# Two-layer attention trunk with top-k, dilated, stick-breaking and forgetting heads

A Trainium2 kernel in Tile, and a series of changes to it. Each change is traced through the code, then its result is given.

The kernel keeps 256 rows of width 2048 in `xs`, transposes them into `xh` in `feed`, and applies the row norms after projection through `rstd`. `project` streams weight pieces through `raw`, `whi` and `wlo` and sums 16 `kt` steps into two PSUM tiles, one for each half of the rows. The first layer runs six dilated heads and ten heads whose keys are the top 64 by `score`; the second runs eight stick-breaking heads and eight heads with a forget bias. Each head's result is transposed into `yh`, and `out_project` adds the output projection to `xs`. The scalar engine does activations and most copies, the vector engine most of the elementwise arithmetic; the order comes from the dependencies tracked on each tile and from the slots of each tag.

## The inputs

The reference program's inputs, by name, type and shape:

~~~text
x: float32 [1, 256, 2048]
norm0: float32 [2048]
w_in0: float32 [2048, 6992]
w_out0: float32 [2048, 2048]
norm1: float32 [2048]
w_in1: float32 [2048, 8200]
b_f1: float32 [8]
w_out1: float32 [2048, 2048]
norm_f: float32 [2048]
~~~

## The kernel

This version passes the check below.

~~~python
import numpy as np
import concourse.bass as bass
import concourse.tile as tile
from concourse import mybir
from concourse._compat import with_exitstack
F32 = mybir.dt.float32
F32R = mybir.dt.float32
AF = mybir.ActivationFunctionType
OP = mybir.AluOpType
PSUM = bass.MemoryType.PSUM
P = 128
NT = 2
SEQ = 256
D = 2048
KT = D // P
HD = 128
HA, HB, HC, HDD = 10, 6, 8, 8
NI, DI = 16, 64
TOPK = 64
EPS = 1e-6
BIG = 1.0e30
O0 = np.cumsum([0, HA * HD, HD, HD, NI * DI, DI, NI, HB * HD, HB * HD, HB * HD]).tolist()
O1 = np.cumsum([0, HC * HD, HC * HD, HC * HD, HDD * HD, HDD * HD, HDD * HD, HDD]).tolist()
def _inter(base, dim):
    half = dim // 2
    r = np.empty(dim, np.int64)
    r[0::2] = base + np.arange(half)
    r[1::2] = base + half + np.arange(half)
    return r
def _cols0():
    qa, ka, va, iq, ik, iw, qb, kb, vb, g = O0
    ch = [np.concatenate([_inter(ka, HD), np.arange(va, va + HD), _inter(ik, DI), np.arange(iw, iw + NI)])]
    for c in range(2):
        ch.append(np.concatenate([_inter(iq + (8 * c + h) * DI, DI) for h in range(8)]))
    for h in range(HB):
        ch.append(np.concatenate([_inter(qb + h * HD, HD), _inter(kb + h * HD, HD),
                                  np.arange(vb + h * HD, vb + (h + 1) * HD),
                                  np.arange(g + (HA + h) * HD, g + (HA + h + 1) * HD)]))
    for h in range(0, HA, 2):
        ch.append(np.concatenate([_inter(qa + h * HD, HD), _inter(qa + (h + 1) * HD, HD),
                                  np.arange(g + h * HD, g + (h + 2) * HD)]))
    return ch
def _cols1():
    qc, kc, vc, qd, kd, vd, fl, g = O1
    r = lambda b, h: np.arange(b + h * HD, b + (h + 1) * HD)
    ch = [np.concatenate([r(qc, 0), r(kc, 0), np.arange(fl, fl + HDD)]),
          np.concatenate([r(vc, 0), r(g, 0)])]
    for h in range(1, HC):
        ch.append(np.concatenate([r(qc, h), r(kc, h), r(vc, h), r(g, h)]))
    for h in range(HDD):
        ch.append(np.concatenate([r(qd, h), r(kd, h), r(vd, h), r(g, HC + h)]))
    return ch
FIRST = (1, 1, 2, 4, 4, 4)
REST = (4, 4, 4, 4)
def _plan(widths, first):
    out, off = [], 0
    for i, w in enumerate(widths):
        pc, kt = [], 0
        for n in (FIRST if (first and i == 0) else REST):
            pc.append((off, kt, n))
            off += P * n * w
            kt += n
        out.append((w, pc))
    return out, off
def _tile_w(w, cols, plan):
    parts = []
    for c, (_, pc) in zip(cols, plan):
        wc = w[:, c]
        for _, kt, n in pc:
            parts.append(wc[kt * P:(kt + n) * P].reshape(n, P, -1).transpose(1, 0, 2).reshape(-1))
    return np.ascontiguousarray(np.concatenate(parts))
C0, C1 = _cols0(), _cols1()
CO = [np.arange(i * 512, (i + 1) * 512) for i in range(4)]
PL0, N0 = _plan([len(c) for c in C0], True)
PL1, N1 = _plan([len(c) for c in C1], False)
PLO, NO = _plan([512] * 4, False)
ROWS0 = np.concatenate([np.arange((HA + h) * HD, (HA + h + 1) * HD) for h in range(HB)] + [np.arange(HA * HD)])
CW = 1792
RW = 1280
def _consts():
    q = np.arange(P)[:, None]
    k = np.arange(P)[None, :]
    f = np.float32
    tri = (q <= k).astype(f)
    one = np.ones((P, P), f)
    ntri = -(q >= k).astype(f)
    caus = np.where(k <= q, 0.0, BIG).astype(f)
    nmask = np.concatenate([caus, np.zeros((P, P), f), caus], 1)
    def dil(d):
        c = (d >= 0) & (d <= 128)
        c = c.astype(np.int64) + ((d >= 0) & (d % 4 == 0)) + ((d >= 0) & (d % 16 == 0))
        return np.where(c > 0, -np.log(np.maximum(c, 1).astype(np.float64)), BIG).astype(f)
    bmask = np.concatenate([dil(q - k), dil(q + P - np.arange(SEQ)[None, :])], 1)
    sm = np.where(q < k, 0.0, -BIG).astype(f)
    smask = np.concatenate([sm, np.zeros((P, P), f), sm], 1)
    return np.ascontiguousarray(np.concatenate([np.eye(P, dtype=f), tri, one, ntri, -one, nmask, bmask, smask], 1))
def _rope():
    f = np.float32
    pos = np.arange(SEQ).astype(f)
    def tab(dim):
        half = dim // 2
        inv = (f(10000.0) ** (-np.arange(half, dtype=f) / f(half))).astype(f)
        ang = pos[:, None] * inv[None, :]
        c, s = np.cos(ang).astype(f), np.sin(ang).astype(f)
        return np.repeat(c, 2, 1), np.stack([-s, s], -1).reshape(SEQ, dim)
    c, s = tab(HD)
    sc = f(-(HD ** -0.5))
    t = np.concatenate([c * sc, c, s * sc, s], 1).astype(f)
    ci, si = tab(DI)
    t = np.concatenate([t, ci, si], 1)
    return np.ascontiguousarray(t.reshape(NT, P, -1).transpose(1, 0, 2).reshape(P, -1))
@with_exitstack
def trunk(ctx, tc, x, g0, g1, w0, wo0, w1, wo1, bf, gf, consts, rope, out):
    nc = tc.nc
    cp = ctx.enter_context(tc.tile_pool(name="cp", bufs=1))
    wp = ctx.enter_context(tc.tile_pool(name="wp", bufs=3))
    hp = ctx.enter_context(tc.tile_pool(name="hp", bufs=2))
    pj = ctx.enter_context(tc.tile_pool(name="pj", bufs=2, space=PSUM))
    pa = ctx.enter_context(tc.tile_pool(name="pa", bufs=2, space=PSUM))
    cons = cp.tile([P, CW], F32, name="cons")
    rt = cp.tile([P, NT, RW // 2], F32, name="rt")
    xs = cp.tile([P, NT, D], F32, name="xs")
    gn = cp.tile([P, 2, KT], F32, name="gn")
    bfs = cp.tile([P, HDD], F32, name="bfs")
    nc.gpsimd.dma_start(cons[:, 0:P], consts[:, 0:P])
    nc.gpsimd.dma_start(gn[:, 0, :], g0)
    for c in range(4):
        for th in range(NT):
            nc.scalar.dma_start(xs[:, th, c * 512:(c + 1) * 512],
                                x[th * P:(th + 1) * P, c * 512:(c + 1) * 512])
    nc.gpsimd.dma_start(rt.rearrange("p a b -> p (a b)"), rope)
    nc.gpsimd.dma_start(cons[:, P:CW], consts[:, P:CW])
    nc.gpsimd.dma_start(gn[:, 1, :], g1)
    nc.gpsimd.dma_start(bfs, bf)
    ident = cons[:, 0:128]
    tri1 = cons[:, 128:384]
    tri = cons[:, 128:256]
    ones = cons[:, 256:384]
    ntri = cons[:, 384:512]
    nones = cons[:, 512:640]
    nmask = cons[:, 640:1024]
    bmask = cons[:, 1024:1408]
    smask = cons[:, 1408:1792]
    xh = cp.tile([P, KT, SEQ], F32R, name="xh")
    xl = cp.tile([P, KT, SEQ], F32R, name="xl")
    yh = cp.tile([P, KT, SEQ], F32R, name="yh")
    yl = cp.tile([P, KT, SEQ], F32R, name="yl")
    ss = cp.tile([P, 3, NT, 4], F32, name="ss")
    rstd = cp.tile([P, 3, NT], F32, name="rstd")
    mhalf = cp.tile([P, NT], F32, name="mhalf")
    nc.gpsimd.memset(mhalf, -0.5)
    def sumsq(i, th, c):
        j = hp.tile([P, 512], F32, name="sq", tag="sq", bufs=1)
        nc.scalar.activation(j, xs[:, th, c * 512:(c + 1) * 512], AF.Square, accum_out=ss[:, i, th, c:c + 1])
    def norm(i):
        r = rstd[:, i, :]
        nc.vector.tensor_reduce(r, ss[:, i, :, :], axis=mybir.AxisListType.X, op=OP.add)
        nc.vector.tensor_scalar(r, r, 1.0 / D, EPS, op0=OP.mult, op1=OP.add)
        nc.gpsimd.tensor_tensor(r, r, mhalf, op=OP.pow)
    def feed(i, c):
        for k2 in range(c * 4, c * 4 + 4, 2):
            pt = pa.tile([P, 2, SEQ], F32, name="tp", tag="tp", bufs=2)
            for j in range(2):
                for th in range(NT):
                    nc.tensor.transpose(pt[:, j, th * P:(th + 1) * P],
                                        xs[:, th, (k2 + j) * P:(k2 + j + 1) * P], ident)
            for j in range(2):
                kt = k2 + j
                gs = gn[:, i, kt:kt + 1]
                nc.scalar.activation(xh[:, kt, :], pt[:, j, :], AF.Copy, scale=gs)
                nc.vector.scalar_tensor_tensor(xl[:, kt, :], pt[:, j, :], gs, xh[:, kt, :],
                                               op0=OP.mult, op1=OP.subtract)
    def project(wd, chunk, ah, al):
        w, pieces = chunk
        ps = [pj.tile([P, 512], F32, name=f"pj{th}", tag=f"pj{th}") for th in range(NT)]
        for off, kt0, n in pieces:
            raw = wp.tile([P, n * w], F32, name="raw", tag="raw")
            nc.sync.dma_start(raw, wd[off:off + P * n * w].rearrange("(p f) -> p f", p=P))
            for j0 in range(0, n, 2):
                m = min(2, n - j0)
                hi = wp.tile([P, m * w], F32R, name="whi", tag="whi", bufs=4)
                lo = wp.tile([P, m * w], F32R, name="wlo", tag="wlo", bufs=4)
                rw = raw[:, j0 * w:(j0 + m) * w]
                nc.scalar.activation(hi, rw, AF.Copy)
                nc.vector.tensor_tensor(lo, rw, hi, op=OP.subtract)
                for j in range(m):
                    kt = kt0 + j0 + j
                    for th in range(NT):
                        o = ps[th][:, 0:w]
                        a = ah[:, kt, th * P:(th + 1) * P]
                        b = al[:, kt, th * P:(th + 1) * P]
                        wh = hi[:, j * w:(j + 1) * w]
                        wl = lo[:, j * w:(j + 1) * w]
                        nc.tensor.matmul(o, a, wh, start=(kt == 0), stop=(kt == KT - 1))
        return ps
    def rotate(dst, src, cos, sin, shape, nm):
        n = int(np.prod(shape))
        t1 = hp.tile([P, 512], F32, name=nm + "1", tag="rt1", bufs=2)
        t2 = hp.tile([P, 512], F32, name=nm + "2", tag="rt2", bufs=2)
        if len(shape) == 2:
            r, m = shape
            v = lambda a: a.rearrange("p (r m) -> p r m", r=r)
            nc.vector.tensor_tensor(v(t1[:, 0:n]), v(src), cos.unsqueeze(1).to_broadcast([P, r, m]), op=OP.mult)
            sw = src.rearrange("p (r m two) -> p r m two", r=r, two=2)[:, :, :, ::-1]
            sb = sin.rearrange("p (m two) -> p m two", two=2).unsqueeze(1).to_broadcast([P, r, m // 2, 2])
            nc.vector.tensor_tensor(t2[:, 0:n].rearrange("p (r m two) -> p r m two", r=r, two=2), sw, sb, op=OP.mult)
        else:
            nc.vector.tensor_tensor(t1[:, 0:n], src, cos, op=OP.mult)
            sw = src.rearrange("p (m two) -> p m two", two=2)[:, :, ::-1]
            nc.vector.tensor_tensor(t2[:, 0:n].rearrange("p (m two) -> p m two", two=2), sw,
                                    sin.rearrange("p (m two) -> p m two", two=2), op=OP.mult)
        nc.gpsimd.tensor_tensor(dst, t1[:, 0:n], t2[:, 0:n], op=OP.add)
    def transpose4(srcs, dst, eng):
        pt = pa.tile([P, 512], F32, name="tp", tag="tp", bufs=2)
        n = len(srcs)
        for i, s in enumerate(srcs):
            nc.tensor.transpose(pt[:, i * P:(i + 1) * P], s, ident)
        if eng == "a":
            nc.scalar.activation(dst, pt[:, 0:n * P], AF.Copy)
        else:
            nc.vector.tensor_copy(dst, pt[:, 0:n * P])
    def weigh_out(pT, vs, u, sc, kt):
        po = pa.tile([P, SEQ], F32, name="o", tag="o", bufs=1)
        nc.tensor.matmul(po[:, 0:P], pT[:, 0:P], vs[0], start=True, stop=True)
        nc.tensor.matmul(po[:, P:SEQ], pT[:, P:SEQ], vs[0], start=True, stop=False)
        nc.tensor.matmul(po[:, P:SEQ], pT[:, SEQ:384], vs[1], start=False, stop=True)
        y = hp.tile([P, SEQ], F32, name="y", tag="y", bufs=2)
        for th in range(NT):
            t = slice(th * P, (th + 1) * P)
            nc.vector.scalar_tensor_tensor(y[:, t], po[:, t], sc[:, th:th + 1], u[:, t], op0=OP.mult, op1=OP.mult)
        pt = pa.tile([P, 512], F32, name="tp", tag="tp", bufs=2)
        for th in range(NT):
            t = slice(th * P, (th + 1) * P)
            nc.tensor.transpose(pt[:, t], y[:, t], ident)
        nc.scalar.activation(yh[:, kt, :], pt[:, 0:SEQ], AF.Copy)
        nc.vector.tensor_tensor(yl[:, kt, :], pt[:, 0:SEQ], yh[:, kt, :], op=OP.subtract)
    def softmax_head(qT, kT, nb, vs, u, rs, kt):
        pS = pa.tile([P, 384], F32, name="s", tag="s", bufs=1)
        nc.tensor.matmul(pS[:, 0:P], qT[:, 0:P], kT[:, 0:P], start=True, stop=True)
        nc.tensor.matmul(pS[:, P:384], qT[:, P:SEQ], kT[:, 0:SEQ], start=True, stop=True)
        sn = hp.tile([P, 384], F32, name="sn", tag="sn", bufs=2)
        nm = hp.tile([P, NT], F32, name="nm", tag="nm", bufs=2)
        pr = hp.tile([P, 384], F32, name="pr", tag="pr", bufs=2)
        l = hp.tile([P, NT], F32, name="l", tag="l", bufs=2)
        for th, s in ((0, slice(0, P)), (1, slice(P, 384))):
            nc.vector.tensor_tensor_reduce(sn[:, s], pS[:, s], nb[:, s], op0=OP.add, op1=OP.min, scale=1.0,
                                           scalar=3.0e38, accum_out=nm[:, th:th + 1])
            nc.scalar.activation(pr[:, s], sn[:, s], AF.Exp, scale=-1.0, bias=nm[:, th:th + 1],
                                 accum_out=l[:, th:th + 1])
        sc = hp.tile([P, NT], F32, name="sc", tag="sc", bufs=2)
        nc.vector.reciprocal(sc, l)
        nc.vector.tensor_tensor(sc, sc, rs, op=OP.mult)
        pT = hp.tile([P, 384], F32, name="pT", tag="pT", bufs=2)
        transpose4([pr[:, 0:P], pr[:, P:SEQ], pr[:, SEQ:384]], pT, "a")
        weigh_out(pT, vs, u, sc, kt)
    def out_project(i, wd, c):
        ps = project(wd, PLO[c], yh, yl)
        for th in range(NT):
            s = xs[:, th, c * 512:(c + 1) * 512]
            nc.vector.tensor_tensor(s, ps[th], s, op=OP.add)
            sumsq(i, th, c)
    for c in range(4):
        feed(0, c)
        for th in range(NT):
            sumsq(0, th, c)
    norm(0)
    r0 = rstd[:, 0, :]
    hr0 = cp.tile([P, NT], F32, name="hr0")
    for th in range(NT):
        nc.vector.tensor_scalar(rt[:, th, :], rt[:, th, :], r0[:, th:th + 1], None, op0=OP.mult)
    nc.vector.tensor_scalar(hr0, r0, 0.5, None, op0=OP.mult)
    ps = project(w0, PL0[0], xh, xl)
    vA = cp.tile([P, NT, P], F32, name="vA")
    kA = cp.tile([P, SEQ], F32, name="kA")
    ikT = cp.tile([P, 2, SEQ], F32, name="ikT")
    nc.gpsimd.memset(ikT, 0.0)
    iw = cp.tile([P, NT, NI], F32, name="iw")
    kr = hp.tile([P, 4 * P], F32, name="kr", tag="qk")
    for th in range(NT):
        rotate(kr[:, th * P:(th + 1) * P], ps[th][:, 0:P], rt[:, th, P:2 * P], rt[:, th, 3 * P:4 * P], (P,), "ka")
        b = kr[:, 256 + th * P:256 + th * P + DI]
        rotate(b, ps[th][:, 256:320], rt[:, th, 512:576], rt[:, th, 576:640], (DI,), "ik")
        nc.vector.tensor_copy(kr[:, 256 + th * P + DI:256 + (th + 1) * P], b)
        nc.scalar.activation(vA[:, th, :], ps[th][:, P:2 * P], AF.Copy, scale=r0[:, th:th + 1])
        nc.vector.tensor_scalar(iw[:, th, :], ps[th][:, 320:336], r0[:, th:th + 1], None, op0=OP.mult)
    pt = pa.tile([P, 512], F32, name="tp", tag="tp", bufs=2)
    for i in range(4):
        nc.tensor.transpose(pt[:, i * P:(i + 1) * P], kr[:, i * P:(i + 1) * P], ident)
    nc.scalar.activation(kA, pt[:, 0:256], AF.Copy)
    for j in range(2):
        d = slice(j * DI, (j + 1) * DI)
        nc.scalar.activation(ikT[d, j], pt[d, 256:512], AF.Copy)
    score = cp.tile([P, 384], F32, name="score")
    for c in range(2):
        ps = project(w0, PL0[1 + c], xh, xl)
        iqT = hp.tile([P, NT, 4, P], F32, name="iqT", tag="iqT", bufs=1)
        for th in range(NT):
            qr = hp.tile([P, 512], F32, name="iqr", tag="qk")
            rotate(qr, ps[th], rt[:, th, 512:576], rt[:, th, 576:640], (8, DI), "iq")
            transpose4([qr[:, i * P:(i + 1) * P] for i in range(4)], iqT[:, th].rearrange("p a b -> p (a b)"), "a")
        for h2 in range(4):
            for th, s in ((0, slice(0, P)), (1, slice(P, 384))):
                n = P * (th + 1)
                pS = pa.tile([P, 512], F32, name="s", tag="s", bufs=1)
                nc.tensor.matmul(pS[:, 0:2 * n].rearrange("p (a b) -> p a b", a=2), iqT[:, th, h2, :], ikT[:, :, 0:n],
                                 start=True, stop=True)
                rl = hp.tile([P, 512], F32, name="rl", tag="rl")
                nc.scalar.activation(rl[:, 0:2 * n], pS[:, 0:2 * n], AF.Relu, scale=DI ** -0.5 * NI ** -0.5)
                for j in range(2):
                    h = 8 * c + 2 * h2 + j
                    first = h == 0
                    nc.vector.scalar_tensor_tensor(score[:, s], rl[:, j * n:(j + 1) * n], iw[:, th, h:h + 1],
                                                   nmask[:, s] if first else score[:, s],
                                                   op0=OP.mult, op1=OP.subtract if first else OP.add)
    for th, s in ((0, slice(0, P)), (1, slice(P, 384))):
        for r in range(TOPK // 8):
            m8 = hp.tile([P, 8], F32, name="m8", tag="m8")
            nc.vector.max(m8, score[:, s])
            nc.vector.match_replace(score[:, s], m8, score[:, s], -3.0e38)
    nbA = cp.tile([P, 384], F32, name="nbA")
    nc.vector.tensor_scalar(nbA, score, -2.0e38, BIG, op0=OP.is_gt, op1=OP.mult)
    nc.vector.tensor_tensor(nbA, nbA, nmask, op=OP.max)
    for h in range(HB):
        ps = project(w0, PL0[3 + h], xh, xl)
        qk = hp.tile([P, 512], F32, name="qk", tag="qk")
        v = hp.tile([P, NT, P], F32, name="v", tag="v")
        u = hp.tile([P, SEQ], F32, name="u", tag="u")
        for th in range(NT):
            rotate(qk[:, th * 256:(th + 1) * 256], ps[th][:, 0:256], rt[:, th, 0:256], rt[:, th, 256:512], (256,), "qk")
            nc.scalar.activation(v[:, th], ps[th][:, 256:384], AF.Copy, scale=r0[:, th:th + 1])
            tg = hp.tile([P, 256], F32, name="tg", tag="tg")
            nc.scalar.activation(tg[:, 0:P], ps[th][:, 384:512], AF.Tanh, scale=hr0[:, th:th + 1])
            nc.vector.scalar_tensor_tensor(u[:, th * P:(th + 1) * P], tg[:, 0:P], 1.0, ps[th][:, 384:512],
                                           op0=OP.add, op1=OP.mult)
        qkT = hp.tile([P, 512], F32, name="qkT", tag="qkT")
        transpose4([qk[:, 0:P], qk[:, 256:384], qk[:, P:256], qk[:, 384:512]], qkT, "a")
        softmax_head(qkT[:, 0:256], qkT[:, 256:512], bmask, [v[:, 0], v[:, 1]], u, hr0, h)
    for h2 in range(HA // 2):
        ps = project(w0, PL0[3 + HB + h2], xh, xl)
        qk = hp.tile([P, 512], F32, name="qk", tag="qk")
        u = hp.tile([P, 2, NT, P], F32, name="u2", tag="u2", bufs=1)
        for th in range(NT):
            rotate(qk[:, th * 256:(th + 1) * 256], ps[th][:, 0:256], rt[:, th, 0:P], rt[:, th, 256:384], (2, P), "qq")
            tg = hp.tile([P, 256], F32, name="tg", tag="tg")
            nc.scalar.activation(tg, ps[th][:, 256:512], AF.Tanh, scale=hr0[:, th:th + 1])
            nc.vector.scalar_tensor_tensor(u[:, :, th, :], tg.rearrange("p (a b) -> p a b", a=2), 1.0,
                                           ps[th][:, 256:512].rearrange("p (a b) -> p a b", a=2),
                                           op0=OP.add, op1=OP.mult)
        qkT = hp.tile([P, 512], F32, name="qkT", tag="qkT")
        transpose4([qk[:, 0:P], qk[:, 256:384], qk[:, P:256], qk[:, 384:512]], qkT, "a")
        for j in range(2):
            softmax_head(qkT[:, j * 256:(j + 1) * 256], kA, nbA, [vA[:, 0], vA[:, 1]],
                         u[:, j].rearrange("p a b -> p (a b)"), hr0, HB + 2 * h2 + j)
    for c in range(4):
        out_project(1, wo0, c)
        feed(1, c)
    norm(1)
    r1 = rstd[:, 1, :]
    rr = cp.tile([P, 2, NT], F32, name="rr")
    nc.vector.tensor_scalar(rr[:, 0], r1, HD ** -0.5, None, op0=OP.mult)
    nc.vector.tensor_scalar(rr[:, 1], r1, -(HD ** -0.5), None, op0=OP.mult)
    nr1 = cp.tile([P, NT], F32, name="nr1")
    nc.vector.tensor_scalar(nr1, r1, -1.0, None, op0=OP.mult)
    def scaled_qk(ps, sgn):
        qk = hp.tile([P, 512], F32, name="qk", tag="qk")
        for th in range(NT):
            nc.scalar.activation(qk[:, th * 256:th * 256 + P], ps[th][:, 0:P], AF.Copy, scale=rr[:, sgn, th:th + 1])
            nc.vector.tensor_scalar(qk[:, th * 256 + P:(th + 1) * 256], ps[th][:, P:256], r1[:, th:th + 1], None,
                                    op0=OP.mult)
        qkT = hp.tile([P, 512], F32, name="qkT", tag="qkT")
        transpose4([qk[:, 0:P], qk[:, 256:384], qk[:, P:256], qk[:, 384:512]], qkT, "a")
        return qkT
    def vg1(ps, o):
        v = hp.tile([P, NT, P], F32, name="v", tag="v")
        u = hp.tile([P, SEQ], F32, name="u", tag="u")
        e = hp.tile([P, SEQ], F32, name="e", tag="tg")
        for th in range(NT):
            t = slice(th * P, (th + 1) * P)
            g = ps[th][:, o + P:o + 256]
            nc.scalar.activation(v[:, th], ps[th][:, o:o + P], AF.Copy, scale=r1[:, th:th + 1])
            nc.scalar.activation(e[:, t], g, AF.Exp, scale=nr1[:, th:th + 1])
            nc.vector.tensor_scalar(e[:, t], e[:, t], 1.0, 3.0e38, op0=OP.add, op1=OP.min)
            nc.vector.reciprocal(e[:, t], e[:, t])
            nc.vector.tensor_tensor(u[:, t], g, e[:, t], op=OP.mult)
        return v, u
    logf = cp.tile([P, NT, HDD], F32, name="logf")
    cq = cp.tile([P, NT, HDD], F32, name="cq")
    def forget(ps):
        z = hp.tile([P, NT, HDD], F32, name="fz", tag="fz", bufs=1)
        e = hp.tile([P, NT, HDD], F32, name="fe", tag="fe", bufs=1)
        for th in range(NT):
            nc.vector.scalar_tensor_tensor(z[:, th], ps[th][:, 256:264], r1[:, th:th + 1], bfs,
                                           op0=OP.mult, op1=OP.add)
        nc.scalar.activation(e, z, AF.Abs)
        nc.scalar.activation(e, e, AF.Exp, scale=-1.0)
        nc.scalar.activation(e, e, AF.Ln, bias=1.0)
        nc.vector.scalar_tensor_tensor(logf.rearrange("p a b -> p (a b)"), z.rearrange("p a b -> p (a b)"), 0.0,
                                       e.rearrange("p a b -> p (a b)"), op0=OP.min, op1=OP.subtract)
        pc = pa.tile([P, 2 * HDD], F32, name="s", tag="s", bufs=1)
        nc.tensor.matmul(pc[:, 0:HDD], tri, logf[:, 0], start=True, stop=True)
        nc.tensor.matmul(pc[:, HDD:2 * HDD], ones, logf[:, 0], start=True, stop=False)
        nc.tensor.matmul(pc[:, HDD:2 * HDD], tri, logf[:, 1], start=False, stop=True)
        nc.vector.tensor_copy(cq.rearrange("p a b -> p (a b)"), pc)
    def stick_head(qkT, v, u, kt):
        qT, kT = qkT[:, 0:256], qkT[:, 256:512]
        pZ = pa.tile([P, 384], F32, name="s", tag="s", bufs=1)
        nc.tensor.matmul(pZ[:, 0:256], kT[:, 0:P], qT, start=True, stop=True)
        nc.tensor.matmul(pZ[:, 256:384], kT[:, P:256], qT[:, P:256], start=True, stop=True)
        z = hp.tile([P, 384], F32, name="z", tag="sn")
        nc.vector.tensor_tensor(z, pZ, smask, op=OP.add)
        sp = hp.tile([P, 384], F32, name="sp", tag="pr")
        nc.scalar.activation(sp, z, AF.Abs)
        nc.scalar.activation(sp, sp, AF.Exp, scale=-1.0)
        nc.scalar.activation(sp, sp, AF.Ln, bias=1.0)
        nc.vector.scalar_tensor_tensor(sp, z, 0.0, sp, op0=OP.max, op1=OP.add)
        pW = pa.tile([P, 384], F32, name="s", tag="s", bufs=1)
        nc.tensor.matmul(pW, ntri, sp, start=True, stop=False)
        nc.tensor.matmul(pW[:, P:256], nones, sp[:, 256:384], start=False, stop=True)
        w = hp.tile([P, 384], F32, name="wT", tag="pT")
        nc.vector.tensor_tensor(w, pW, z, op=OP.add)
        nc.scalar.activation(w, w, AF.Exp)
        weigh_out(w, [v[:, 0], v[:, 1]], u, r1, kt)
    ps = project(w1, PL1[0], xh, xl)
    qkT = scaled_qk(ps, 0)
    forget(ps)
    ps = project(w1, PL1[1], xh, xl)
    v, u = vg1(ps, 0)
    stick_head(qkT, v, u, 0)
    for h in range(1, HC):
        ps = project(w1, PL1[1 + h], xh, xl)
        v, u = vg1(ps, 256)
        qkT = scaled_qk(ps, 0)
        stick_head(qkT, v, u, h)
    for h in range(HDD):
        pc = pa.tile([P, 256], F32, name="s", tag="s", bufs=1)
        fb = hp.tile([P, NT, P], F32, name="fb", tag="fb", bufs=1)
        for th in range(NT):
            nc.gpsimd.tensor_scalar(fb[:, th], ones, logf[:, th, h:h + 1], None, op0=OP.mult)
        nc.tensor.matmul(pc[:, 0:256], fb[:, 0], tri1, start=True, stop=False)
        nc.tensor.matmul(pc[:, P:256], fb[:, 1], tri, start=False, stop=True)
        nb = hp.tile([P, 384], F32, name="nb", tag="nb")
        nc.vector.scalar_tensor_tensor(nb[:, 0:P], pc[:, 0:P], cq[:, 0, h:h + 1], nmask[:, 0:P],
                                       op0=OP.subtract, op1=OP.add)
        nc.vector.scalar_tensor_tensor(nb[:, P:384], pc, cq[:, 1, h:h + 1], nmask[:, P:384],
                                       op0=OP.subtract, op1=OP.add)
        ps = project(w1, PL1[1 + HC + h], xh, xl)
        v, u = vg1(ps, 256)
        qkT = scaled_qk(ps, 1)
        softmax_head(qkT[:, 0:256], qkT[:, 256:512], nb, [v[:, 0], v[:, 1]], u, r1, HC + h)
    for c in range(4):
        out_project(2, wo1, c)
    gb = wp.tile([P, D], F32, name="gb", tag="raw")
    nc.sync.dma_start(gb, gf)
    norm(2)
    for th in range(NT):
        for c in range(4):
            s = xs[:, th, c * 512:(c + 1) * 512]
            nc.vector.scalar_tensor_tensor(s, s, rstd[:, 2, th:th + 1], gb[:, c * 512:(c + 1) * 512],
                                           op0=OP.mult, op1=OP.mult)
            nc.sync.dma_start(out[th * P:(th + 1) * P, c * 512:(c + 1) * 512], s)
def kernel(x, norm0, w_in0, w_out0, norm1, w_in1, b_f1, w_out1, norm_f):
    import concourse.bacc as _bacc
    from concourse.bass_utils import run_bass_kernel_spmd as _run
    a = lambda t: np.ascontiguousarray(np.asarray(t))
    w0, wo0, w1, wo1 = (np.asarray(t) for t in (w_in0, w_out0, w_in1, w_out1))
    ins = [
        ("x", a(x).reshape(SEQ, D)),
        ("norm0", a(np.asarray(norm0).reshape(KT, P).T)),
        ("norm1", a(np.asarray(norm1).reshape(KT, P).T)),
        ("w_in0", _tile_w(w0, C0, PL0)),
        ("w_out0", _tile_w(wo0[ROWS0], CO, PLO)),
        ("w_in1", _tile_w(w1, C1, PL1)),
        ("w_out1", _tile_w(wo1, CO, PLO)),
        ("b_f1", a(np.broadcast_to(np.asarray(b_f1)[None, :], (P, HDD)))),
        ("norm_f", a(np.broadcast_to(np.asarray(norm_f)[None, :], (P, D)))),
        ("consts", _consts()),
        ("rope", _rope()),
    ]
    nc = _bacc.Bacc("TRN2", target_bir_lowering=False, num_devices=1)
    arrays, aps = {}, []
    for name, v in ins:
        arrays[f"in_{name}_dram"] = v
        aps.append(nc.dram_tensor(f"in_{name}_dram", v.shape, mybir.dt.from_np(v.dtype), kind="ExternalInput").ap())
    aps.append(nc.dram_tensor("out_0_dram", (SEQ, D), F32, kind="ExternalOutput").ap())
    with tile.TileContext(nc) as tc:
        trunk(tc, *aps)
    r = _run(nc, [arrays], core_ids=[0])
    return r.results[0]["out_0_dram"].reshape(1, SEQ, D)
~~~

## The check

Each version is built for the chip and then run in the instruction-level simulator with its race detector on. The run must end, and the outputs must be finite and agree with the reference within bounds. A version can fail by a data race (a PSUM bank conflict among them), a semaphore race, a deadlock, NaN or inf, wrong values, a read of memory that it has not written, or a refusal by the build. The simulator fills memory that was never written with NaN and refuses most reads of bytes that still belong to an earlier tile. Tile gives a tile its slot at its first write; tiles of one tag take their slots in the order in which the code first writes them, while other ready work may be reordered; a deadlock over slots is found when the kernel is built.

## Change 1, to the kernel above

~~~diff
--- before.py
+++ after.py
@@ -4,7 +4,7 @@
 from concourse import mybir
 from concourse._compat import with_exitstack
 F32 = mybir.dt.float32
-F32R = mybir.dt.float32
+F32R = mybir.dt.float32r
 AF = mybir.ActivationFunctionType
 OP = mybir.AluOpType
 PSUM = bass.MemoryType.PSUM
@@ -91,8 +91,8 @@
         c = c.astype(np.int64) + ((d >= 0) & (d % 4 == 0)) + ((d >= 0) & (d % 16 == 0))
         return np.where(c > 0, -np.log(np.maximum(c, 1).astype(np.float64)), BIG).astype(f)
     bmask = np.concatenate([dil(q - k), dil(q + P - np.arange(SEQ)[None, :])], 1)
-    sm = np.where(q < k, 0.0, -BIG).astype(f)
-    smask = np.concatenate([sm, np.zeros((P, P), f), sm], 1)
+    sm = (q < k).astype(f)
+    smask = np.concatenate([sm, one, sm], 1)
     return np.ascontiguousarray(np.concatenate([np.eye(P, dtype=f), tri, one, ntri, -one, nmask, bmask, smask], 1))
 def _rope():
     f = np.float32
@@ -182,7 +182,7 @@
                 lo = wp.tile([P, m * w], F32R, name="wlo", tag="wlo", bufs=4)
                 rw = raw[:, j0 * w:(j0 + m) * w]
                 nc.scalar.activation(hi, rw, AF.Copy)
-                nc.vector.tensor_tensor(lo, rw, hi, op=OP.subtract)
+                nc.vector.tensor_tensor(lo, rw, hi.bitcast(F32), op=OP.subtract)
                 for j in range(m):
                     kt = kt0 + j0 + j
                     for th in range(NT):
@@ -191,7 +191,9 @@
                         b = al[:, kt, th * P:(th + 1) * P]
                         wh = hi[:, j * w:(j + 1) * w]
                         wl = lo[:, j * w:(j + 1) * w]
-                        nc.tensor.matmul(o, a, wh, start=(kt == 0), stop=(kt == KT - 1))
+                        nc.tensor.matmul(o, a, wh, start=(kt == 0), stop=False)
+                        nc.tensor.matmul(o, a, wl, start=False, stop=False)
+                        nc.tensor.matmul(o, b, wh, start=False, stop=(kt == KT - 1))
         return ps
     def rotate(dst, src, cos, sin, shape, nm):
         n = int(np.prod(shape))
@@ -233,7 +235,7 @@
             t = slice(th * P, (th + 1) * P)
             nc.tensor.transpose(pt[:, t], y[:, t], ident)
         nc.scalar.activation(yh[:, kt, :], pt[:, 0:SEQ], AF.Copy)
-        nc.vector.tensor_tensor(yl[:, kt, :], pt[:, 0:SEQ], yh[:, kt, :], op=OP.subtract)
+        nc.vector.tensor_tensor(yl[:, kt, :], pt[:, 0:SEQ], yh[:, kt, :].bitcast(F32), op=OP.subtract)
     def softmax_head(qT, kT, nb, vs, u, rs, kt):
         pS = pa.tile([P, 384], F32, name="s", tag="s", bufs=1)
         nc.tensor.matmul(pS[:, 0:P], qT[:, 0:P], kT[:, 0:P], start=True, stop=True)
~~~

The change makes `F32R` `float32r`, rebuilds `smask` from ones and zeros, accumulates three products per `kt` in `project`, and reads `hi` and `yh` through `bitcast(F32)` in the residual subtractions. Two things are to be checked: whether the `z` that `stick_head` forms by adding `smask` to `pZ` excludes every masked key, and whether `feed`'s `scalar_tensor_tensor` may take `xh` as a `float32r` operand when it forms `xl`.

`pZ` has keys on partitions and queries on columns, and columns 256:384 hold keys and queries 128 to 255. In `stick_head` only `nc.vector.tensor_tensor(z, pZ, smask, op=OP.add)` masks. `sm = (q < k).astype(f)` is now 1.0 for a key before its query and 0.0 for the other 8,256 of 16,384 entries in a diagonal block. A key at or after its query therefore keeps its logit.

`sp` is then softplus of that logit instead of 0. `ntri` and `nones` sum it from each key to the last, so the highest keys take weight first. For query 128, at logit 0, keys 128 to 255 each take half of what is left, and 2^-128 remains for keys 0 to 127. No exponent exceeds 0, so eight heads write finite, wrong `yh`.

In `feed`, `scalar_tensor_tensor` takes `pt` from PSUM, `xh` from SBUF and one scalar `gs`. The vector engine computes in fp32, and `xh` has 4-byte elements, so nothing in the code or the skill pages rules that operand out. The mask alone spoils the output.

Verdict: it gives wrong values.

Result: the version gave wrong values.

~~~text
output 0 (1, 256, 2048): relative error 9.034e-01 (under 2e-2 is asked for); farthest at (0, 182, 395): -6.106791973114014 for 6.388504505157471
~~~

## Change 2, to the kernel above

~~~diff
--- before.py
+++ after.py
@@ -191,7 +191,9 @@
                         b = al[:, kt, th * P:(th + 1) * P]
                         wh = hi[:, j * w:(j + 1) * w]
                         wl = lo[:, j * w:(j + 1) * w]
-                        nc.tensor.matmul(o, a, wh, start=(kt == 0), stop=(kt == KT - 1))
+                        nc.tensor.matmul(o, a, wh, start=(kt == 0), stop=False)
+                        nc.tensor.matmul(o, a, wl, start=False, stop=False)
+                        nc.tensor.matmul(o, b, wh, start=False, stop=(kt == KT - 1))
         return ps
     def rotate(dst, src, cos, sin, shape, nm):
         n = int(np.prod(shape))
@@ -233,7 +235,7 @@
             t = slice(th * P, (th + 1) * P)
             nc.tensor.transpose(pt[:, t], y[:, t], ident)
         nc.scalar.activation(yh[:, kt, :], pt[:, 0:SEQ], AF.Copy)
-        nc.vector.tensor_tensor(yl[:, kt, :], pt[:, 0:SEQ], yh[:, kt, :], op=OP.subtract)
+        nc.vector.tensor_tensor(yl[:, kt, :], pt[:, 0:SEQ], yh[:, kt, :].bitcast(F32), op=OP.subtract)
     def softmax_head(qT, kT, nb, vs, u, rs, kt):
         pS = pa.tile([P, 384], F32, name="s", tag="s", bufs=1)
         nc.tensor.matmul(pS[:, 0:P], qT[:, 0:P], kT[:, 0:P], start=True, stop=True)
~~~

The change has `project` accumulate `a`·`wh`, `a`·`wl` and `b`·`wh` for each `kt`, and reads `yh` through `bitcast(F32)` in `weigh_out`, with `F32R` still `float32`. Two things are to be checked: whether the `start` and `stop` flags keep all three products of every `kt` in one sum per `ps[th]`, and whether `lo`, `xl` and `yl` hold written, correct residuals wherever `project` reads them.

`project` runs `kt` from 0 to 15 with three matmuls per `kt` and `th`, so 48 go into each `ps[th]`. Only `a` with `wh` at `kt` 0 has `start` true, and only `b` with `wh` at `kt` 15 has `stop` true. The Trainium skill's page "PSUM — Partial Sum Buffer" states that such a start clears the written bits of its whole bank, and that matmuls land in issue order. Tags `pj0` and `pj1` lie in different banks, so neither start disturbs the other sum. The first product overwrites columns `0:w` and the other 47 add.

`hi` is a float32 copy of `rw`, so `lo` is written and zero. `feed` writes `xl` for all 16 `kt` as `pt` times `gs` less the same product in `xh`, zero up to one fp32 rounding. `weigh_out` is called with `kt` 0 to 15 in each layer and writes `yl` as `pt` less its copy. `bitcast(F32)` of a float32 tile changes no bit. The tile dependencies place every read after these writes, so the added terms leave the sum as it was to within fp32 rounding.

Verdict: it passes the check.

Result: the version passed the check.

## Change 3, on top of change 2

~~~diff
--- before.py
+++ after.py
@@ -4,7 +4,7 @@
 from concourse import mybir
 from concourse._compat import with_exitstack
 F32 = mybir.dt.float32
-F32R = mybir.dt.float32
+F32R = mybir.dt.float32r
 AF = mybir.ActivationFunctionType
 OP = mybir.AluOpType
 PSUM = bass.MemoryType.PSUM
@@ -168,7 +168,7 @@
                 kt = k2 + j
                 gs = gn[:, i, kt:kt + 1]
                 nc.scalar.activation(xh[:, kt, :], pt[:, j, :], AF.Copy, scale=gs)
-                nc.vector.scalar_tensor_tensor(xl[:, kt, :], pt[:, j, :], gs, xh[:, kt, :],
+                nc.vector.scalar_tensor_tensor(xl[:, kt, :], pt[:, j, :], gs, xh[:, kt, :].bitcast(F32),
                                                op0=OP.mult, op1=OP.subtract)
     def project(wd, chunk, ah, al):
         w, pieces = chunk
@@ -182,7 +182,7 @@
                 lo = wp.tile([P, m * w], F32R, name="wlo", tag="wlo", bufs=4)
                 rw = raw[:, j0 * w:(j0 + m) * w]
                 nc.scalar.activation(hi, rw, AF.Copy)
-                nc.vector.tensor_tensor(lo, rw, hi, op=OP.subtract)
+                nc.vector.tensor_tensor(lo, rw, hi.bitcast(F32), op=OP.subtract)
                 for j in range(m):
                     kt = kt0 + j0 + j
                     for th in range(NT):
~~~

The change makes `F32R` `float32r` and reads `xh` in `feed` and `hi` in `project` through `bitcast(F32)` when the residuals are formed. Two things are to be checked: whether the residuals `xl`, `yl` and `lo` carry what rounding removes, so that `project`'s three products stay within the bounds, and whether every `float32r` tile has a producer and readers whose dtypes the build accepts.

Whatever rounding of `rw` `nc.scalar.activation(hi, rw, AF.Copy)` stores in the `float32r` tile, `hi.bitcast(F32)` reads those stored bits, so `lo` is what the store removed. `xl` subtracts the stored `xh` from `pt` times `gs`, and `yl` the stored `yh` from `pt`. With the operands written as `a` plus `b` and `wh` plus `wl`, the three products omit only `b` times `wl` and the rounding of the residuals themselves. Both are a residual of a residual: if a residual were one part in 100 of its operand, they would be near one in 10,000. That is small against the outputs and moves only near ties in `score`.

The `float32r` tiles are `xh`, `xl`, `yh`, `yl`, `whi` and `wlo`. Each is written by an activation or a vector subtraction that has the tile itself as output. Every matmul on them pairs two `float32r` operands into a float32 `ps[th]`. Their only other readers are the three subtractions, which see float32 through `bitcast`, with the same 4-byte elements and shapes. No instruction mixes the two dtypes among its inputs.

Verdict: it passes the check.

Result: the version passed the check.

## Change 4, on top of change 3

~~~diff
--- before.py
+++ after.py
@@ -91,8 +91,8 @@
         c = c.astype(np.int64) + ((d >= 0) & (d % 4 == 0)) + ((d >= 0) & (d % 16 == 0))
         return np.where(c > 0, -np.log(np.maximum(c, 1).astype(np.float64)), BIG).astype(f)
     bmask = np.concatenate([dil(q - k), dil(q + P - np.arange(SEQ)[None, :])], 1)
-    sm = np.where(q < k, 0.0, -BIG).astype(f)
-    smask = np.concatenate([sm, np.zeros((P, P), f), sm], 1)
+    sm = (q < k).astype(f)
+    smask = np.concatenate([sm, one, sm], 1)
     return np.ascontiguousarray(np.concatenate([np.eye(P, dtype=f), tri, one, ntri, -one, nmask, bmask, smask], 1))
 def _rope():
     f = np.float32
@@ -191,9 +191,7 @@
                         b = al[:, kt, th * P:(th + 1) * P]
                         wh = hi[:, j * w:(j + 1) * w]
                         wl = lo[:, j * w:(j + 1) * w]
-                        nc.tensor.matmul(o, a, wh, start=(kt == 0), stop=False)
-                        nc.tensor.matmul(o, a, wl, start=False, stop=False)
-                        nc.tensor.matmul(o, b, wh, start=False, stop=(kt == KT - 1))
+                        nc.tensor.matmul(o, a, wh, start=(kt == 0), stop=(kt == KT - 1))
         return ps
     def rotate(dst, src, cos, sin, shape, nm):
         n = int(np.prod(shape))
~~~

The change rebuilds `smask` from ones and zeros and leaves `project` one `float32r` matmul per `kt`, of `a` and `wh`. Two things are to be checked: whether the product without the `wl` and `b` terms is accurate enough for the `score` selection and the output bounds, and whether adding `smask` to `pZ` in `stick_head` removes every masked key from `sp` and `w`.

`project` issues 16 matmuls into each `ps[th]`, with `start` at `kt` 0 and `stop` at `kt` 15; `wl` and `b` are sliced, but no matmul reads them. Each operand loses the part that rounding to `float32r` takes off, and the sums stay in fp32. `nmask` and `bmask` still carry 1.0e30, so no key that they exclude comes back. This place costs precision only.

In `stick_head`, `smask` is added to `pZ`, whose partitions are keys. `sm = (q < k).astype(f)` is 0.0 for a key at or after its query, so `z` there is the plain logit and nothing pushes it far below zero. At logit 0, `sp` is 0.693 where a masked key must give 0, and `w` is the exponential of `z` less the `sp` of this key and every later one.

Query 200 has 56 such keys, 200 to 255. Each takes half of the remaining weight, which leaves 2^-56 for the 200 keys before it. Eight heads write rows of this kind to `yh`, so the output is finite and wrong.

Verdict: it gives wrong values.

Result: the version gave wrong values.

~~~text
output 0 (1, 256, 2048): relative error 9.034e-01 (under 2e-2 is asked for); farthest at (0, 182, 395): -6.106945991516113 for 6.388504505157471
~~~

## Change 5, on top of change 3

~~~diff
--- before.py
+++ after.py
@@ -340,7 +340,7 @@
     for h2 in range(HA // 2):
         ps = project(w0, PL0[3 + HB + h2], xh, xl)
         qk = hp.tile([P, 512], F32, name="qk", tag="qk")
-        u = hp.tile([P, 2, NT, P], F32, name="u2", tag="u2", bufs=1)
+        u = hp.tile([P, 2, NT, P], F32, name="u2", tag="u2")
         for th in range(NT):
             rotate(qk[:, th * 256:(th + 1) * 256], ps[th][:, 0:256], rt[:, th, 0:P], rt[:, th, 256:384], (2, P), "qq")
             tg = hp.tile([P, 256], F32, name="tg", tag="tg")
~~~

The change drops `bufs=1` from the `u2` tile, so that its tag takes the two slots that `hp` gives by default. Two things are to be checked: whether the second `u2` slot fits in the SBUF left by `cp`, `wp` and the other `hp` tags, and whether each `u` stays intact until both `softmax_head` calls of its `h2` iteration have read it.

Per partition, `cp` takes 101,952 bytes: 65,536 for `xh`, `xl`, `yh` and `yl`, 16,384 for `xs`, 7,168 for `cons`, 5,120 for `rt` and 7,744 for the rest. `wp` takes 57,344: three `raw` slots of 8,192 and four slots each of `whi` and `wlo` at 4,096. The `hp` tags other than `u2` take 48,368. A `u2` tile is 512 fp32 values, 2,048 bytes, and now has two slots. The sum is 211,760, or 212,000 with every slot rounded up to 32 bytes. The Trainium skill's page "SBUF — State Buffer" gives about 208 KiB usable, so the second slot fits.

The loop makes five `u` tiles, which share the two slots. Two `scalar_tensor_tensor` writes, one per `th`, fill the whole tile. `weigh_out` reads it twice per call, four times over both `softmax_head` calls. A slot passes to a later tile only when all accesses of the old tile are done, so no later tile's write reaches `u` before its fourth read.

Verdict: it passes the check.

Result: the version passed the check.
